# A change to a kernel

A Trainium2 kernel in raw Bass. Each change is traced through the code before it is run; then its result is given, and at the end why.

## The inputs

From the reference program:

~~~python
D_MODEL = 1024
BATCH = 1
SEQ = 256
DEPTH = 1
MEM_LEN = 256
CONV_CH = D_MODEL
CONV_K = 31
DIFF_HEADS = D_MODEL // 128
DIFF_HEAD_DIM = 64
DIFF_V_DIM = 2 * DIFF_HEAD_DIM
DIFF_WIDTH = DIFF_HEADS * DIFF_V_DIM
X_HEADS = 4
X_HEAD_DIM = D_MODEL // X_HEADS
X_WIDTH = X_HEADS * X_HEAD_DIM
N_BRANCH = 3
Q_BLOCK = 128
IN_SIZES = (
    2 * CONV_CH,
    CONV_CH,
    DIFF_WIDTH,
    DIFF_WIDTH,
    DIFF_WIDTH,
    DIFF_WIDTH,
    X_WIDTH,
    X_WIDTH,
    N_BRANCH * D_MODEL,
)
IN_COLS = sum(IN_SIZES)
IN_SPLITS = tuple(int(c) for c in np.cumsum(IN_SIZES)[:-1])
D_MIX = D_MODEL
SB_HEADS = 8
SB_HEAD_DIM = 64
D_SB = SB_HEADS * SB_HEAD_DIM
D_RG = D_MIX - D_SB
RG_BLOCKS = 8
RG_BLOCK_DIM = D_RG // RG_BLOCKS
CONV_WIDTH = 4
RG_C = 8.0
D_IN_PROJ = 3 * D_SB + 2 * D_RG
PEER_HEADS = 8
PEER_N_KEYS = 128
PEER_N_EXPERTS = PEER_N_KEYS * PEER_N_KEYS
PEER_D_KEY = 256
PEER_HALF = PEER_D_KEY // 2
PEER_TOPK = 16
TOKEN_CHUNK = 128
EPS = 1e-6
def setup_inputs(seed=0):
    out = dict(first_inputs(seed))
    for name, value in second_inputs(seed + 1).items():
        if name != "x":
            out[name + "_2"] = value
    return out
def setup_inputs(seed=0):
    import zlib
    import numpy as np
    out = dict(_drawn_inputs(seed))
    spreads = {}
    factors = {'mem_norm_g': 7.937,
     'conv_dw_b': 3.051,
     'conv_ln_g': 2.833,
     'conv_ln_b': 5.416,
     'diff_qn_g': 2.732,
     'diff_kn_g': 2.849,
     'lambda_q2': 200.0,
     'x_qn_g': 8.0,
     'x_kn_g': 8.0,
     'q_norm_2': 5.853,
     'k_norm_2': 5.684,
     'rg_b_a_2': 37.653,
     'rg_b_x_2': 23.326,
     'out_norm_sb_2': 12.649,
     'out_norm_rg_2': 13.187,
     'norm_ffn_2': 12.388,
     'lambda_q1': 3.922,
     'diff_subln_g': 3.641}
    for name, (base, spread) in spreads.items():
        noise = np.random.default_rng([zlib.crc32(name.encode()), seed]).standard_normal(out[name].shape)
        drawn = base * np.exp(spread * noise) if base else spread * noise
        out[name] = __import__('jax').numpy.asarray(drawn.astype(out[name].dtype))
    for name, factor in factors.items():
        out[name] = (out[name] * factor).astype(out[name].dtype)
    return out
~~~

## The kernel

This version passes the check below. Parts that the changes do not touch are left out, as marked.

~~~python
from contextlib import ExitStack
from functools import partial
from itertools import chain
import concourse.bass as bass
from concourse import mybir
P = 128
F32 = mybir.dt.float32
F32R = mybir.dt.float32r
U32 = mybir.dt.uint32
ALU = mybir.AluOpType
ACT = mybir.ActivationFunctionType
AX = mybir.AxisListType.X
LN = "natural_log"
LN_EXP, EXP_TANH = "natural_log_exp_and_others", "exp_and_others"
SQRT, GELU_TANH = "sqrt_and_others", "gelu_apprx_tanh_and_others"
T = 256
TT = T // P
D = 1024
KT = D // P
SLOT = 512
PIECE = 256
PIECES = SLOT // PIECE
# ... lines 23 to 34 left out
RG_WIDTH = 4
# ... lines 36 to 63 left out
    def mark(self, kind, key=None, *others, by=1):
        value = self.values[kind] = self.values.get(kind, 0) + by
        for name in (("#" + kind, value), (kind, key), *others):
            self.names[name] = kind, value
        return self.sem(kind), by
# ... lines 69 to 73 left out
class Ring:
# ... lines 75 to 77 left out
    def take(self, use, place=None):
        i = self.n % len(self.buffers) if place is None else place
        self.n = i + 1
        self.place[use], self.prior[use], self.holder[i] = i, self.holder[i], use
        return self.buffers[i]
    def ap(self, use):
        return self.buffers[self.place[use]]
    def free(self, use):
        prior = self.prior[use]
        return None if prior is None else (self.name + " free", prior)
# ... lines 88 to 101 left out
class Slot:
    def __init__(self, name, w, column, pair, token_major, order):
        self.name, self.w, self.column, self.pair = name, w, column, pair
        self.token_major, self.order, self.pieces = token_major, order, []
def weight_slots():
    COL_CGATE, COL_Q, COL_K, COL_V = 2 * D, 3 * D, 4 * D, 5 * D
    COL_DGATE, COL_XQ, COL_XGATE, COL_MERGE = 6 * D, 7 * D, 8 * D, 9 * D
    LATE_FIRST = [4, 5, 6, 7, 0, 1, 2, 3]
    slots, slot = [], {}
    def add_slots(pair, *made, token_major=False, order=range(KT)):
        for name, w, column in made:
            slot[name] = Slot(name, w, column, pair, token_major, list(order))
            slots.append(slot[name])
    for i in range(2):
        add_slots("x", (f"ua{i}", "w_in", i * SLOT), (f"ub{i}", "w_in", D + i * SLOT))
# ... lines 117 to 124 stand in the diff
              token_major=True)
    add_slots("x", *((f"{g}{i}", "w_in", c + i * SLOT) for g, c in (
        ("dg", COL_DGATE), ("xg", COL_XGATE)) for i in range(2)))
    add_slots("diff", *((f"dp{i}", "w_diff_proj", i * SLOT) for i in range(2)),
              token_major=True)
    add_slots("x", *((f"cg{i}", "w_in", COL_CGATE + i * SLOT) for i in range(2)))
    add_slots("xg", *((f"xp{i}", "w_x_proj", i * SLOT) for i in range(2)),
              token_major=True)
    add_slots("conv", *((f"cp{i}", "w_conv_proj", i * SLOT) for i in range(2)),
              token_major=True)
    add_slots("y", *((f"o{i}", "w_out", i * SLOT) for i in range(2)), token_major=True)
    add_slots("b2", ("xr", "w_in_2", 3 * D_SB), ("q2", "w_in_2", 0), ("k2", "w_in_2", D_SB),
              ("g2", "w_in_2", 3 * D_SB + D_RG))
    add_slots("b2", ("v2", "w_in_2", 2 * D_SB), token_major=True)
# ... lines 139 to 149 left out
def build(nc, known, x, mem, vectors, weights, rg_w_a, rg_w_x, norm_ffn, sub_keys_t, experts,
          out):
    with ExitStack() as ctx:
# ... lines 153 to 157 left out
        mark, now, at = marks.mark, marks.now, marks.at
# ... lines 159 to 167 left out
        work = Ring("work", [work_two[:, 0:4 * T], work_one[:, :], work_two[:, 4 * T:8 * T]])
        probs = Ring("probs", [sb(f"probs{i}", [2, 384]) for i in range(2)])
        probs_t = Ring("probs_t", [early_small[:, 640 + i * 512:1152 + i * 512] for i in range(2)])
        ident, ones, ones64, later = (sb(n, [P]) for n in (
# ... lines 172 to 185 left out
        units = Ring("unit", [psum(f"unit{i}", 1024) for i in range(3)])
# ... lines 187 to 189 left out
        def tm(b):
            return b[:, :].rearrange("p (t c) -> p t c", t=TT)
        def tiles4(ap):
            return ap.rearrange("p (j t) -> p j t", j=4)
        def flat(ap):
            return ap.rearrange("p k t -> p (k t)")
        def v(name, i=0, n=1):
            first = VECTOR_AT[name][0]
# ... lines 198 to 203 stand in the diff
            return ap[:, :, i * SLOT:(i + 1) * SLOT]
        EPS6, EPS5, ONE = (col[:, i:i + 1] for i in range(3))
        LAM = col[:, 8:9]
        used = [12]
        def cols(n):
            used[0] += n
            return col[:, used[0] - n:used[0]]
# ... lines 211 to 216 stand in the diff
        rg_u, rg_z, rg_z2, rg_acc, neg4sp = (cols(RG_TILES) for _ in range(5))
        half_ba, half_bx = cols(RG_TILES), cols(RG_TILES)
        late = cols(D_SB // P + RG_TILES + KT)
        sb_gain, rg_gain, ffn_gain_cm = late[:, 0:4], late[:, 4:8], late[:, 8:16]
        mix_inv = cols(2 * TT)
        rg_inv, sb_inv = ([mix_inv[:, TT * i + t:TT * i + t + 1] for t in range(TT)]
                          for i in range(2))
        x_tm, mem_tm = tm(big[3]), tm(big[7])
        x_in, mem_in, out_tm = (a.rearrange("(t p) c -> p t c", p=P) for a in (x, mem, out))
        q_cm, k_cm, v_tm = cm(big[0]), cm(big[1]), tm(big[2])
        xq_cm, xk_cm, xv_tm = cm(big[4]), cm(big[5]), tm(big[6])
        conv_places = [big[3][:, i * T:(i + 1) * T] for i in range(2)]
        merge = [tm(big[1]), tm(big[2]), tm(big[7])]
# ... lines 230 to 267 left out
        slots, slot, pieces = weight_slots()
# ... lines 269 to 275 left out
        for use in ("x sq0", "x sq1", "lambda", "th0", "th1", "mem sq0", "mem sq1", "q0", "k0",
                    "q1", "k1", "xq0", "xq1", "xk0", "xk1", "dn0", "dn1", "dg0", "dg1", "xg0",
# ... lines 278 to 280 left out
            work.take(use)
        for use in (*(f"d{h}" for h in range(DIFF_HEADS)), *(f"x{h}" for h in range(X_HEADS))):
            probs.take(use)
            probs_t.take(use)
        HEAD_NORMS = {}
        for i in range(2):
            for name, dst, gain, per_head, dim in (
                    ("q", q_cm, qg, 1, DIFF_HEAD_DIM),
                    ("k", k_cm, v("diff_kn_g"), 1, DIFF_HEAD_DIM),
# ... lines 290 to 295 stand in the diff
        early_space.close()
        waiting_raw = [sb(f"w_waiting{i}", [KT, PIECE]) for i in range(2)]
        raw = Ring("raw", [*w_raw, *waiting_raw, cm(big[4]), cm(early_small)])
        for p in range(PIECES_ALL):
            raw.take(p, p % 2 if p < FIRST_UNDER else p - FIRST_UNDER)
            split.take(p, None if p < FIRST_UNDER else 0)
        load_order = [*range(FIRST_UNDER), FIRST_UNDER + 4, FIRST_UNDER + 5, FIRST_UNDER,
                      FIRST_UNDER + 2, FIRST_UNDER + 3, FIRST_UNDER + 1]
        second_pair = ("piece", max(p for p in range(FIRST_UNDER) if split.place[p] == 1))
        RAW_FREE = {FIRST_UNDER + 4: ("rg out", None), FIRST_UNDER + 5: ("normed", "k2"),
                    FIRST_UNDER + 2: second_pair, FIRST_UNDER + 3: second_pair}
        rows = [sb(f"row{i}", [2 * D])[:, :] for i in range(4)]
        rows = [flat(conv_in[:, :, :])[:, 0:2 * D], big[2][:, :], big[0][:, :], big[1][:, :],
# ... lines 309 to 316 left out
        heads = [(t, h) for i in range(4) for t in range(TT) for h in (2 * i, 2 * i + 1)]
# ... lines 318 to 336 left out
        def pe(e):
            W = Reached(at)
            def products(s, part):
# ... lines 340 to 351 left out
                for a, b in tiles:
                    if s.token_major:
                        k, here, to = (s.order[part * KT // PIECES + a], slice(b * P, (b + 1) * P),
# ... lines 355 to 358 left out
                    else:
                        k, here, to = (s.order[b], slice(a * P, (a + 1) * P),
# ... lines 361 to 385 left out
            def turn_half(pair, src, half, ready, place=None):
                name = f"{pair} turn{half}"
                unit = units.take(name, place)
                for bank in range(2):
                    for wait in W(*ready, units.free(name), ("ident", None)):
                        e.wait_ge(*wait)
                    for j in range(2):
                        k = 4 * half + 2 * bank + j
                        for t in range(TT):
                            to = (2 * bank + j) * T + t * P
                            m = e.transpose(unit[:, to:to + P], src[:, t, k * P:(k + 1) * P],
                                            ident[:, :])
                    m.then_inc(*mark("turned", (pair, 2 * half + bank)))
# ... lines 399 to 402 left out
            def head_sums(name, place=None):
                sq, unit = work.ap(name), units.take(name + " sums", place)
                for wait in W(("sq", name), units.free(name + " sums"), ("const", None)):
                    e.wait_ge(*wait)
                per_head, dim = HEAD_NORMS[name][2:]
                weights = ones64 if dim == 64 else ones
                if per_head == 1:
                    for g in range(2):
                        m = e.matmul(unit[:, g * 512:(g + 1) * 512], weights[:, :],
                                     sq[:, g * 512:(g + 1) * 512], start=True, stop=True)
                else:
                    for g in range(2):
                        for j in range(2):
                            a = 2 * g + j
# ... lines 417 to 422 stand in the diff
                for wait in W(("sq", name), units.free(name + " sums")):
                    e.wait_ge(*wait)
                for g in range(2):
                    m = e.matmul(unit[:, g * 512:(g + 1) * 512], ones[:, :],
                                 sq[:, g * 512:(g + 1) * 512], start=True, stop=True)
                m.then_inc(*mark("sums", name))
            def diff_scores(h):
                unit = units.take(f"d{h}")
                for wait in W(("normed", f"q{h // 4}"), ("normed", f"k{h // 4}"),
                              units.free(f"d{h}")):
                    e.wait_ge(*wait)
                for m in range(2):
                    part = slice(64 * m, 64 * m + 64)
# ... lines 436 to 440 left out
            def diff_turn(h):
                bank, p = banks.take(f"d{h} turn"), probs.ap(f"d{h}")
                for wait in W(("probs", f"d{h}"), banks.free(f"d{h} turn")):
# ... lines 444 to 456 left out
            def cross_scores(h):
                unit = units.take(f"x{h}")
                for wait in W(("normed", f"xq{h // 2}"), ("normed", f"xk{h // 2}"),
# ... lines 460 to 467 left out
            def cross_turn(h):
                bank, p = banks.take(f"x{h} turn"), flat(probs.ap(f"x{h}")[:, :, :])
                for wait in W(("probs", f"x{h}"), banks.free(f"x{h} turn")):
# ... lines 471 to 499 left out
            def sb_logits(g, place):
# ... lines 501 to 506 left out
                for m in range(2):
                    to = slice(512 * m + t * one_tile, 512 * m + (t + 1) * one_tile)
# ... lines 509 to 511 left out
                for wait in W(("normed", "q2"), ("normed", "k2")):
                    e.wait_ge(*wait)
                for kt in range(t + 1):
                    for n, i in enumerate(some):
                        for m in range(2):
                            part = slice(64 * m, 64 * m + 64)
                            to = 512 * m + kt * 256 + n * P
# ... lines 519 to 606 left out
            def turn_tile(t, place):
                name = f"h3 turn{t}"
                unit = units.take(name, place)
                for wait in W(("x2", t), units.free(name), ("ident", None)):
                    e.wait_ge(*wait)
                for half in range(2):
# ... lines 613 to 615 left out
                    m.then_inc(*mark("turned", ("h3", t, half)))
# ... lines 617 to 624 left out
            def turn_queries(t):
                bank = banks.take(("turn queries", t))
                for wait in W(("queries_tm", t), banks.free(("turn queries", t)), ("ident", None)):
# ... lines 628 to 658 left out
            turn_input("x", x_tm)
            for s in slots[:4]:
                project(s)
            pending = None
            for n, s in enumerate(attention):
                if s.name == "v0":
                    turn_input("mem", mem_tm)
# ... lines 666 to 672 stand in the diff
                pending = s.name if s.name in HEAD_NORMS else {10: "dn0", 12: "dn1"}.get(n)
                if 0 <= n - 5 < DIFF_HEADS - 1:
                    diff_values(n - 5)
                if 0 <= n - 4 < DIFF_HEADS:
                    diff_turn(n - 4)
                if 0 <= n - 3 < DIFF_HEADS:
                    diff_scores(n - 3)
# ... lines 680 to 757 left out
        def act(e):
            W = Reached(at)
            held = [None]
            def table(*sets):
                if held[0] not in sets:
                    e.preload_act_table_set(sets[0])
                    held[0] = sets[0]
            def hi(p):
                if p < PIECES_ALL:
                    before_it = split.prior[p]
# ... lines 768 to 770 left out
                    e.copy(split.ap(p)[0][:, :, :], raw.ap(p)[:, :, :]).then_inc(*mark("hi", p))
            def first_hi(half):
# ... lines 773 to 775 left out
                e.copy(split.ap(0)[0][:, k, :], w_raw[0][:, k, :]).then_inc(
# ... lines 777 to 782 left out
            def inverse_rms(name, src, ready):
                halves, ss = inv_rms[name]
                junk = work.ap(f"{name} sq1")
                for half in range(2):
# ... lines 787 to 789 left out
                    i = e.activation(junk[:, c], src[:, 1, c], ACT.Square,
                                     accum_out=halves[:, half, 1:2])
# ... lines 792 to 795 left out
                e.activation(ss, ss, ACT.Sqrt, bias=EPS6, scale=1.0 / D).then_inc(
                    *mark("root", name))
            def scale_tokens(name, dst, src):
                for half in range(2):
# ... lines 800 to 802 left out
                    e.activation(dst[:, 1, c], src[:, 1, c], ACT.Copy,
                                 scale=inv_rms[name][1][:, 1:2]).then_inc(
                        *mark("scaled_act", (name, half), ("scaled", name, half, 1)))
            def turn_input(pair, gain=None, ahead_of=(None, None), halves=range(2)):
                in_hi = pairs.ap(pair)[0]
                for half in halves:
# ... lines 809 to 811 left out
                    for bank in range(2):
                        k0 = 4 * half + 2 * bank
                        for wait in W(("turned", (pair, 2 * half + bank)), pairs.free(pair),
# ... lines 815 to 821 left out
                        else:
                            for j in range(2):
                                to = (2 * bank + j) * T
                                e.activation(in_hi[:, k0 + j, :], unit[:, to:to + T], ACT.Copy,
                                             scale=v(gain, k0 + j)).then_inc(
                                    *mark("in_hi", (pair, k0 + j)))
            def tile_squares_b2(half):
# ... lines 829 to 831 left out
                e.activation(work.ap("b2 sq1")[:, c], x_res[:, 1, c], ACT.Square,
                             accum_out=inv_rms["b2"][0][:, half, 1:2]).then_inc(
                    *mark("tile squares", half, *([("squares", "b2")] if half else [])))
            def split_input(pair, src, ready, quarters=range(4)):
                for i in quarters:
# ... lines 837 to 839 left out
                    e.copy(pairs.ap(pair)[0][:, k, :], src[:, k, :]).then_inc(
                        *mark("in_hi", (pair, 2 * i)))
            def head_copy(name):
                dst = HEAD_NORMS[name][0]
                for wait in W(("slot", name)):
                    e.wait_ge(*wait)
                e.copy(dst, tiles4(units.ap(name)[:, :])).then_inc(
                    *mark("copied", name, ("unit free", name)))
                head_squares(name)
            def head_squares(name):
                dst = HEAD_NORMS[name][0]
                for wait in W(("copied", name), work.free(name)):
# ... lines 852 to 857 stand in the diff
                for wait in W(("sums", name)):
                    e.wait_ge(*wait)
                e.activation(sq[:, 0:n], unit[:, 0:n], ACT.Ln, bias=EPS6,
                             scale=1.0 / mean_over).then_inc(
                    *mark("ln", name, ("unit free", name + " sums")))
            def inverse_root(name, n, mean_over):
                sq = work.ap(name)
                log_mean(name, n, mean_over)
                table(EXP_TANH)
                for wait in W(("ln", name)):
                    e.wait_ge(*wait)
                e.activation(sq[:, 0:n], sq[:, 0:n], ACT.Exp, scale=-0.5).then_inc(
                    *mark("root", name))
            def head_logs(name):
                log_mean(name, 4 * T, SB_HEAD_DIM)
            def head_exps(name):
                table(EXP_TANH)
                for wait in W(("ln", name)):
                    e.wait_ge(*wait)
                e.activation(work.ap(name)[:, :], work.ap(name)[:, :], ACT.Exp, scale=-0.5).then_inc(
                    *mark("root", name))
            def rg_tanh(i):
                dst, bias = ((gate_r, half_ba), (gate_i, half_bx))[i]
# ... lines 881 to 884 left out
                for j in range(RG_TILES):
                    a = e.activation(dst[:, j, :], unit[:, j * T:(j + 1) * T], ACT.Tanh, scale=0.5,
                                     bias=bias[:, j:j + 1])
                a.then_inc(*mark("gates", i, ("unit free", f"rg{i}")))
            def head_root(name):
                per_head, dim = HEAD_NORMS[name][2:]
                inverse_root(name, 4 * T // per_head, dim)
            def values_copy(name, dst):
                for wait in W(("slot", name)):
                    e.wait_ge(*wait)
                e.copy(dst, tm(units.ap(name))).then_inc(
                    *mark("values", name, ("unit free", name)))
            def diff_exps(h):
# ... lines 898 to 901 left out
                for i, c in ((0, slice(0, 256)), (2, slice(256, 384))):
                    for m in range(2):
                        a = e.activation(p[:, m, c], p[:, m, c], ACT.Exp,
                                         bias=few[:, i + m:i + m + 1],
                                         accum_out=few[:, 4 + i + m:5 + i + m])
                a.then_inc(*mark("exps", f"d{h}"))
            def diff_turned(h):
                for wait in W(("probs_turned", f"d{h}"), probs_t.free(f"d{h}")):
                    e.wait_ge(*wait)
                e.copy(probs_t.ap(f"d{h}")[:, 0:384], banks.ap(f"d{h} turn")[:, 0:384]).then_inc(
                    *mark("probs_t", f"d{h}", ("bank free", f"d{h} turn")))
            def diff_attended(h):
                for wait in W(("mixed", f"d{h}")):
                    e.wait_ge(*wait)
                e.copy(q_cm[:, h, :], banks.ap(f"d{h} values")[:, 0:256]).then_inc(
                    *mark("attended", f"d{h}", ("bank free", f"d{h} values")))
            def diff_norm_squares(i):
                for wait in W(("attended", f"d{4 * i + 3}"), work.free(f"dn{i}")):
                    e.wait_ge(*wait)
                e.activation(tiles4(work.ap(f"dn{i}")[:, :]), half_of(q_cm, i),
                             ACT.Square).then_inc(*mark("sq", f"dn{i}"))
            def cross_exps(h):
# ... lines 924 to 928 left out
                for qt in range(TT):
                    c = slice(qt * T, (qt + 1) * T)
                    a = e.activation(p[:, c], unit[:, c], ACT.Exp, bias=few[:, qt:qt + 1],
                                     accum_out=few[:, 4 + qt:5 + qt])
                a.then_inc(*mark("exps", f"x{h}", ("unit free", f"x{h}")))
            def cross_turned(h):
                for wait in W(("probs_turned", f"x{h}"), probs_t.free(f"x{h}")):
                    e.wait_ge(*wait)
                e.copy(probs_t.ap(f"x{h}")[:, :], banks.ap(f"x{h} turn")[:, :]).then_inc(
# ... lines 938 to 944 left out
            def half_tanh(name):
# ... lines 946 to 948 left out
                e.activation(work.ap(name)[:, :], units.ap(name)[:, :], ACT.Tanh,
                             scale=0.5).then_inc(*mark("tanh", name))
            def conv_silu(half):
# ... lines 952 to 954 left out
                e.activation(tiles4(work.ap(f"z{half}")[:, :]), half_of(conv_acc, half), ACT.Tanh,
                             scale=2.0).then_inc(*mark("tanh", f"z{half}"))
            def sb_logs(g):
                ln, z = sb_logs_at[g], units.ap(f"sb{g}")[:, :]
                table(LN_EXP)
                for wait in W(("logits", f"sb{g}"), ("turned", ("b2", 3)), ("logits", "rg1")):
                    e.wait_ge(*wait)
                e.activation(ln, z, ACT.Abs).then_inc(*mark("act_step"))
                e.wait_ge(*at(now("act_step"))[1:])
                e.activation(ln, ln, ACT.Exp, scale=-1.0).then_inc(*mark("act_step"))
                e.wait_ge(*at(now("act_step"))[1:])
                e.activation(ln, ln, ACT.Ln, bias=ONE).then_inc(*mark("sb_ln", g))
            def sb_exp(g):
# ... lines 968 to 971 left out
                e.activation(lb, lb, ACT.Exp).then_inc(*mark("sb weights", g))
# ... lines 973 to 988 left out
            def mix_squares(name, src, ready):
# ... lines 990 to 992 left out
                e.activation(work.ap(name)[:, 0:n].rearrange("p (j t) -> p j t", j=4), src,
                             ACT.Square).then_inc(*mark("sq", name))
            def mix_root(t):
# ... lines 996 to 1000 left out
                e.activation(dst, src, ACT.Sqrt, bias=EPS6, scale=1.0 / D_SB).then_inc(
                    *mark("root", f"mix{t}", ("bank free", f"mix sums{t}")))
            def tile_squares(t):
# ... lines 1004 to 1006 left out
                e.activation(h3[:, t, :], x_res[:, t, :], ACT.Square, accum_out=ss).then_inc(
                    *mark("squares", ("h3", t)))
            def tile_root(t):
# ... lines 1010 to 1013 left out
                e.activation(ss, ss, ACT.Sqrt, bias=EPS6, scale=1.0 / D).then_inc(
                    *mark("root", ("h3", t)))
            def turned_tile(t):
                here, unit = slice(t * P, (t + 1) * P), units.ap(f"h3 turn{t}")
                for half in range(2):
                    for wait in W(("turned", ("h3", t, half)), pairs.free("h3")):
# ... lines 1020 to 1024 left out
            def first_queries_copy(t):
# ... lines 1026 to 1028 left out
                e.copy(here, tiles4(banks.ap(("first queries", t))[:, :])).then_inc(
                    *mark("queries_tm", t, ("bank free", ("first queries", t))))
            def turned_queries_copy(t):
# ... lines 1032 to 1034 left out
                e.copy(here, tiles4(banks.ap(("turn queries", t))[:, :])).then_inc(
                    *mark("queries", (0, t), ("bank free", ("turn queries", t))))
            def score_copies(i, tiles=range(TT)):
                for t in tiles:
# ... lines 1039 to 1042 left out
                    e.activation(scores[t, i],
                                 banks.ap(("score", i, t))[:, :].rearrange(
                                     "p (s n) -> p s n", s=4), ACT.Copy,
                                 scale=inv_rms["h3"][1][:, t:t + 1]).then_inc(
                        *mark("side_ready", (i, t), ("bank free", ("score", i, t))))
            def queries_copy(i):
                for t in range(TT):
# ... lines 1050 to 1052 left out
                    e.copy(queries[:, :, c], tiles4(units.ap(f"pq{i}")[:, :])[:, :, c]).then_inc(
                        *mark("queries", (i, t), *([("unit free", f"pq{i}")] if t else [])))
            def choose_exp(head):
# ... lines 1056 to 1059 left out
                e.activation(weight[t][:, h * PEER_TOPK:(h + 1) * PEER_TOPK], best, ACT.Exp,
                             bias=lowest[t][:, h:h + 1],
                             accum_out=total[t][:, h:h + 1]).then_inc(*mark("pick_exps", head))
            def spread_value(g):
# ... lines 1064 to 1074 left out
                e.activation(diag_places[g % 12], ident[:, :], ACT.Copy, scale=here).then_inc(
# ... lines 1076 to 1083 left out
            for wait in W(("pool consts", None), ("ident", None)):
                e.wait_ge(*wait)
            e.copy(ident_r[:, :], ident[:, :])
            e.copy(mask_r[:, :], mask).then_inc(*mark("mask_r"))
            e.dma_start(mem_tm, mem_in).then_inc(*mark("load_mem", None, ("loaded", "mem"), by=16))
# ... lines 1089 to 1091 left out
            e.activation(lam_dots, lam_dots, ACT.Exp).then_inc(*mark("lam_exps"))
            for s in slots[:4]:
                ahead(s)
                if s.name[:2] == "ub":
                    i = int(s.name[2])
                    table(EXP_TANH)
                    for wait in W(("slot", s.name), work.free(f"th{i}")):
                        e.wait_ge(*wait)
                    e.activation(work.ap(f"th{i}")[:, :], units.ap(s.name)[:, :], ACT.Tanh,
                                 scale=0.5).then_inc(
                        *mark("tanh", s.name, ("unit free", s.name)))
            pending = None
            for n, s in enumerate(attention):
                name = s.name
                if name == "v0":
                    turn_input("mem", "mem_norm_g")
                exps = []
                if 0 <= n - 4 < DIFF_HEADS:
# ... lines 1110 to 1120 stand in the diff
                    values_copy(name, v_tm[:, :, i * SLOT:(i + 1) * SLOT])
                elif name[:2] == "xv":
                    i = int(name[2])
                    values_copy(name, xv_tm[:, :, i * SLOT:(i + 1) * SLOT])
                else:
                    i = int(name[1])
                    if i == 0:
                        diff_attended(DIFF_HEADS - 1)
                        diff_norm_squares(1)
                    table(EXP_TANH)
                    for wait in W(("slot", name), ("attended", f"d{DIFF_HEADS - 1}")):
                        e.wait_ge(*wait)
# ... lines 1133 to 1139 stand in the diff
                pending = name if name in HEAD_NORMS else {10: "dn0", 12: "dn1"}.get(n)
                if 0 <= n - 5 < DIFF_HEADS - 1:
                    diff_attended(n - 5)
                if 0 <= n - 4 < DIFF_HEADS:
                    diff_turned(n - 4)
                if n == 10:
                    diff_norm_squares(0)
# ... lines 1147 to 1160 left out
            e.activation(work.ap("mean")[:, 0:T], units.ap("mean")[:, 0:T], ACT.Copy,
                         scale=1.0 / D).then_inc(*mark("mean", None, ("unit free", "mean")))
# ... lines 1163 to 1166 left out
            for half in range(2):
                for wait in W(("centred", None), work.free(f"var{half}")):
                    e.wait_ge(*wait)
                e.activation(tiles4(work.ap(f"var{half}")[:, :]), half_of(conv_acc, half),
                             ACT.Square).then_inc(*mark("sq", f"var{half}"))
# ... lines 1172 to 1176 left out
            e.activation(work.ap("rs")[:, 0:T], units.ap("variance")[:, 0:T], ACT.Sqrt, bias=EPS5,
                         scale=1.0 / D).then_inc(*mark("root", "rs", ("unit free", "variance")))
# ... lines 1179 to 1203 left out
            e.activation(inv_rms["b2"][1], inv_rms["b2"][1], ACT.Sqrt, bias=EPS6,
                         scale=1.0 / D).then_inc(*mark("root", "b2"))
            for wait in W(("inverse", "b2"), ("squares", "b2")):
                e.wait_ge(*wait)
            for t in range(TT):
                a = e.activation(b2_scales[:, t * P:(t + 1) * P], ident[:, :], ACT.Copy,
                                 scale=inv_rms["b2"][1][:, t:t + 1])
# ... lines 1211 to 1226 left out
            e.activation(rg_u, rg_u, ACT.Exp, scale=-1.0).then_inc(*mark("lam_exp"))
# ... lines 1228 to 1233 left out
            e.copy(b2_inv, banks.ap("b2 inv")[:, 0:T]).then_inc(
# ... lines 1235 to 1242 left out
            for j in range(RG_TILES):
# ... lines 1244 to 1246 left out
                e.activation(decay[:, j, :], gate_r[:, j, :], ACT.Exp, scale=by,
                             bias=by).then_inc(*mark("act_step"))
# ... lines 1249 to 1256 left out
            e.activation(gate_r, gate_r, ACT.Sqrt).then_inc(*mark("root", "rest"))
# ... lines 1258 to 1263 left out
            for wait in W(("g2 scaled", None)):
# ... lines 1265 to 1311 left out
            for g in range(ALL_PICKS):
# ... lines 1313 to 1324 left out
                for t in range(TT):
                    if g == min(final_pick[t] + 7, ALL_PICKS - 1):
                        for wait in W(("y_out", (t, 1))):
                            e.wait_ge(*wait)
                        e.dma_start(out_tm[:, t, SLOT:D], x_res[:, t, SLOT:D]).then_inc(
                            *mark(f"out{t}1", by=16))
        def dve(e):
# ... lines 1332 to 1349 left out
            def convolve_some(n, taps=taps):
                for _ in range(min(n, len(taps))):
# ... lines 1352 to 1355 left out
                    for wait in W(("tap", t, k - 1) if k else ("u", t // 4), ("gains", None)):
# ... lines 1357 to 1370 left out
            def inverse_rms(name, src, ready):
# ... lines 1372 to 1385 left out
                for wait in W(("root", name)):
# ... lines 1387 to 1396 left out
            def turn_input(pair, gain=None, ahead_of=(None, None), halves=range(2)):
                in_hi, in_lo = pairs.ap(pair)
                for half in halves:
# ... lines 1400 to 1402 left out
                    for bank in range(2):
# ... lines 1404 to 1406 left out
                        if gain is None:
                            for wait in W(("in_hi", (pair, k0))):
                                e.wait_ge(*wait)
                            turned = unit[:, bank * 512:(bank + 1) * 512]
# ... lines 1411 to 1415 left out
                        else:
                            for wait in W(("in_hi", (pair, k0 + 1)), ("loaded", "vec")):
                                e.wait_ge(*wait)
                            for j in range(2):
                                to = (2 * bank + j) * T
# ... lines 1421 to 1434 left out
            def tile_squares_b2(half):
# ... lines 1436 to 1438 left out
                e.tensor_tensor_reduce(
                    out=work.ap("b2 sq0")[:, c], in0=x_res[:, 0, c], in1=x_res[:, 0, c], scale=1.0,
                    scalar=0.0, op0=ALU.mult, op1=ALU.add,
                    accum_out=inv_rms["b2"][0][:, half, 0:1]).then_inc(
                    *mark("tile squares dve", half, *([("work free", "b2 sq0")] if half else [])))
            def scale_slot(name, dst, kind, *done):
                for wait in W(("slot", name), ("b2 inv", None)):
                    e.wait_ge(*wait)
                e.tensor_tensor(dst, tiles4(units.ap(name)[:, :]), b2_inv4, ALU.mult).then_inc(
                    *mark(kind, name, ("unit free", name), *done))
            def head_scale(name):
                dst, gain, per_head, _ = HEAD_NORMS[name]
                n = 4 * T // per_head
                for wait in W(("root", name), ("gains", None)):
                    e.wait_ge(*wait)
                for j in range(per_head):
                    part = dst[:, j:4:per_head, :]
                    i = e.scalar_tensor_tensor(
                        out=part, in0=part, scalar=gain[:, j:j + 1],
# ... lines 1458 to 1463 stand in the diff
                    e.wait_ge(*wait)
                e.scalar_tensor_tensor(out=o, in0=o, scalar=subln_g,
                                       in1=tiles4(work.ap(name)[:, :]), op0=ALU.mult,
                                       op1=ALU.mult).then_inc(
                    *mark("normed", name, ("work free", name)))
            def diff_tops(h):
                name = f"d{h}"
# ... lines 1471 to 1488 left out
            def diff_probs(h):
# ... lines 1490 to 1493 left out
                for wait in W(("exps", name)):
# ... lines 1495 to 1520 left out
            def cross_probs(h):
                name = f"x{h}"
                p, sums = flat(probs.ap(name)[:, :, :]), softmax_small[h % 2][:, 4:6]
                for wait in W(("exps", name)):
# ... lines 1525 to 1533 left out
            def gate_slot(name, o, ready):
# ... lines 1535 to 1542 left out
                e.tensor_tensor(o, o, tiles4(g), ALU.mult).then_inc(
# ... lines 1544 to 1556 left out
            def square_sum():
                a, b = (work.ap(f"var{half}")[:, :] for half in range(2))
                for wait in W(("sq", "var0"), ("sq", "var1")):
# ... lines 1560 to 1613 left out
            def mix_inverse(t):
                here = mix_inv[:, 3:4] if t else mix_inv[:, 0:3]
                for wait in W(("root", f"mix{t}")):
# ... lines 1617 to 1643 left out
            def tile_inverse(t):
                ss = inv_rms["h3"][1][:, t:t + 1]
                for wait in W(("root", ("h3", t))):
                    e.wait_ge(*wait)
                e.reciprocal(ss, ss).then_inc(*mark("inverse", ("h3", t)))
            def normed_tile(t):
                for wait in W(("inverse", ("h3", t)), ("ffn gain", None)):
# ... lines 1651 to 1654 left out
            def top(values, out_s, out_i, eights, *ready):
                for n in eights:
                    c = slice(8 * n, 8 * n + 8)
                    for wait in W(now("choose") if "choose" in marks.values else ("sq", "mix sB"), *ready):
# ... lines 1659 to 1752 left out
            def dot_product(g):
# ... lines 1754 to 1757 left out
                e.tensor_tensor_reduce(
                    out=row_u, in0=h3[:, t, :], in1=row_u, scale=1.0, scalar=0.0, op0=ALU.mult,
                    op1=ALU.add, accum_out=dot[t][:, n:n + 1]).then_inc(*mark("dot", g))
# ... lines 1761 to 1818 left out
            s.then_inc(*mark("gains"))
            for s in slots[:4]:
                ahead(s, convolve=0)
                if s.name[:2] == "ub":
# ... lines 1823 to 1825 left out
                    e.scalar_tensor_tensor(
                        out=conv_in[:, 4 * i:4 * i + 4, CONV_K - 1:],
                        in0=tiles4(work.ap(f"th{i}")[:, :]), scalar=1.0,
                        in1=tiles4(units.ap(f"ua{i}")[:, :]), op0=ALU.add, op1=ALU.mult).then_inc(
                        *mark("u", i, ("unit free", f"ua{i}"), ("work free", f"th{i}")))
            pending = None
            for n, s in enumerate(attention):
                if s.name == "v0":
                    turn_input("mem", "mem_norm_g")
                norms = []
                if 0 <= n - 4 < DIFF_HEADS:
# ... lines 1837 to 1847 stand in the diff
                pending = s.name if s.name in HEAD_NORMS else {10: "dn0", 12: "dn1"}.get(n)
                if 0 <= n - 3 < DIFF_HEADS:
                    diff_tops(n - 3)
                if 0 <= n - 11 < X_HEADS:
                    cross_tops(n - 11)
            convolve_some(len(taps))
            ahead(slot["dg0"])
            gate_slot("dg0", half_of(q_cm, 0), ("normed", "dn0"))
            ahead(slot["dg1"], convolve=4, taps=shared_taps)
            gate_slot("dg1", half_of(q_cm, 1), ("normed", "dn1"))
# ... lines 1858 to 1874 left out
            for wait in W(("root", "rs")):
# ... lines 1876 to 1935 left out
            for wait in W(("root", "b2")):
# ... lines 1937 to 2008 left out
            for wait in W(now("rg_step"), ("root", "rest")):
# ... lines 2010 to 2078 left out
        def pool(e):
            W = Reached(at)
            def convolve(tiles):
                for k in range(POOL_TAPS if tiles[0] == SHARED_TILE else CONV_K):
                    for t, product in zip(tiles, conv_places):
# ... lines 2084 to 2086 left out
                        if k == 0:
                            for wait in W(("u", t // 4), ("gains", None), ("in_lo", "x", KT - 1)):
# ... lines 2089 to 2237 left out
    for _ in range(2):
# ... lines 2239 to 2245 left out
~~~

## The check

Each version is built for the chip and then run in the instruction-level simulator with its race detector on. The run must end, and the outputs must be finite and agree with the reference within bounds. A version can fail by a data race, a semaphore race, a deadlock, NaN or inf, wrong values, a read of memory that it has not written, or a refusal by the build. The simulator fills memory that was never written with NaN and refuses most reads of bytes that still belong to an earlier tile.

## Change 1, to the kernel above

~~~diff
--- before.py
+++ after.py
@@ -117,8 +117,10 @@
     for i in range(2):
         add_slots("x", (f"q{i}", "w_in", COL_Q + i * SLOT), (f"k{i}", "w_in", COL_K + i * SLOT))
         add_slots("x", (f"v{i}", "w_in", COL_V + i * SLOT), token_major=True)
-    add_slots("x", *((f"xq{i}", "w_in", COL_XQ + i * SLOT) for i in range(2)))
-    add_slots("mem", *((f"xk{i}", "w_mem_kv", i * SLOT) for i in range(2)))
+    add_slots("x", *((f"xq{i}", "w_in", COL_XQ + i * SLOT) for i in range(2)),
+              token_major=True)
+    add_slots("mem", *((f"xk{i}", "w_mem_kv", i * SLOT) for i in range(2)),
+              token_major=True)
     add_slots("mem", *((f"xv{i}", "w_mem_kv", D + i * SLOT) for i in range(2)),
               token_major=True)
     add_slots("x", *((f"m{i}", "w_in", COL_MERGE + i * SLOT) for i in range(6)),
@@ -198,6 +200,8 @@
             return vec[:, first + i:first + i + n]
         def by_tokens(piece):
             return flat(piece[:, :, :]).rearrange("p (k n) -> p k n", n=SLOT)
+        def tm_half(ap):
+            return flat(ap).rearrange("p (t c) -> p t c", t=TT)
         def half_of(ap, i):
             return ap[:, 4 * i:4 * i + 4, :]
         def columns_of(ap, i):
@@ -211,6 +215,7 @@
         inv_rms = {name: (cols(2 * TT).rearrange("p (h t) -> p h t", h=2), cols(TT))
                    for name in ("x", "mem", "b2", "h3")}
         lam_dots = cols(2)
+        head_rms = cols(2 * TT)
         qg, subln_g, xq_g, q2_g = cols(1), cols(1), cols(2), cols(1)
         half_dw = v("conv_dw", 0, KT * CONV_K)
         softmax_small = [cols(16) for _ in range(2)]
@@ -290,6 +295,7 @@
                     ("xq", xq_cm, xq_g, 2, X_HEAD_DIM),
                     ("xk", xk_cm, v("x_kn_g", 0, 2), 2, X_HEAD_DIM)):
                 HEAD_NORMS[f"{name}{i}"] = half_of(dst, i), gain, per_head, dim
+        BY_TOKENS = ("xq0", "xq1", "xk0", "xk1")
         HEAD_NORMS["q2"] = q2_cm, q2_g, 1, SB_HEAD_DIM
         HEAD_NORMS["k2"] = k2_cm, v("k_norm_2"), 1, SB_HEAD_DIM
         FIRST_UNDER = slot["pq1"].pieces[0]
@@ -417,6 +423,16 @@
                             m = e.matmul(unit[:, g * T:(g + 1) * T], weights[:, :],
                                          sq[:, a * T:(a + 1) * T], start=j == 0, stop=j == 1)
                 m.then_inc(*mark("sums", name))
+            def head_turn(name):
+                src, unit = tm_half(HEAD_NORMS[name][0]), units.take(name + " turn")
+                for wait in W(("scaled heads", name), units.free(name + " turn")):
+                    e.wait_ge(*wait)
+                for j in range(4):
+                    for t in range(TT):
+                        to = j * T + t * P
+                        m = e.transpose(unit[:, to:to + P], src[:, t, j * P:(j + 1) * P],
+                                        ident[:, :])
+                m.then_inc(*mark("turned heads", name))
             def diff_norm_sums(i):
                 name = f"dn{i}"
                 sq, unit = work.ap(name), units.take(name + " sums")
@@ -666,7 +682,9 @@
                 project(s)
                 if s.name == "m0":
                     diff_values(DIFF_HEADS - 1)
-                if pending in HEAD_NORMS:
+                if pending in BY_TOKENS:
+                    head_turn(pending)
+                elif pending in HEAD_NORMS:
                     head_sums(pending)
                 elif pending:
                     diff_norm_sums(int(pending[2:]))
@@ -852,6 +870,43 @@
                     e.wait_ge(*wait)
                 e.activation(tiles4(work.ap(name)[:, :]), dst, ACT.Square).then_inc(
                     *mark("sq", name))
+            def head_copy_by_tokens(name):
+                dst = tm_half(HEAD_NORMS[name][0])
+                for wait in W(("slot", name)):
+                    e.wait_ge(*wait)
+                e.copy(dst, tm(units.ap(name))).then_inc(
+                    *mark("copied", name, ("unit free", name)))
+                dim = HEAD_NORMS[name][3]
+                before_it = BY_TOKENS.index(name) - 1
+                for wait in W(("copied", name), work.free(name),
+                              ("scaled heads", BY_TOKENS[before_it]) if before_it >= 0 else None):
+                    e.wait_ge(*wait)
+                for t in range(TT):
+                    for h in range(SLOT // dim):
+                        c = slice(h * dim, (h + 1) * dim)
+                        i = 2 * t + h
+                        a = e.activation(work.ap(name)[:, i * dim:(i + 1) * dim], dst[:, t, c],
+                                         ACT.Square, accum_out=head_rms[:, i:i + 1])
+                a.then_inc(*mark("sq", name, ("work free", name)))
+            def head_roots_by_tokens(name):
+                table(LN_EXP)
+                for wait in W(("sq", name)):
+                    e.wait_ge(*wait)
+                e.activation(head_rms, head_rms, ACT.Ln, bias=EPS6,
+                             scale=1.0 / HEAD_NORMS[name][3]).then_inc(*mark("ln", name))
+                for wait in W(("ln", name)):
+                    e.wait_ge(*wait)
+                e.activation(head_rms, head_rms, ACT.Exp, scale=-0.5).then_inc(
+                    *mark("root", name))
+            def head_gains(name):
+                dst, gain, per_head, _ = HEAD_NORMS[name]
+                unit = tiles4(units.ap(name + " turn")[:, :])
+                for wait in W(("turned heads", name), ("gains", None)):
+                    e.wait_ge(*wait)
+                for j in range(per_head):
+                    a = e.activation(dst[:, j:4:per_head, :], unit[:, j:4:per_head, :], ACT.Copy,
+                                     scale=gain[:, j:j + 1])
+                a.then_inc(*mark("normed", name, ("unit free", name + " turn")))
             def log_mean(name, n, mean_over):
                 sq, unit = work.ap(name), units.ap(name + " sums")
                 table(LN)
@@ -1110,11 +1165,15 @@
                     exps.append(partial(diff_exps, n - 4))
                 if 0 <= n - 12 < X_HEADS:
                     exps.append(partial(cross_exps, n - 12))
+                if pending in BY_TOKENS:
+                    exps.insert(0, partial(head_roots_by_tokens, pending))
                 ahead(s, between=exps)
                 if n == 0:
                     inverse_rms("mem", mem_tm, lambda half: ("loaded", "mem"))
                     scale_tokens("mem", mem_tm, mem_tm)
-                if name in HEAD_NORMS:
+                if name in BY_TOKENS:
+                    head_copy_by_tokens(name)
+                elif name in HEAD_NORMS:
                     head_copy(name)
                 elif name[0] == "v":
                     i = int(name[1])
@@ -1133,7 +1192,9 @@
                     e.activation(columns_of(merge[i // 2], i % 2), tm(units.ap(name)),
                                  ACT.Tanh, scale=0.5).then_inc(
                         *mark("merge", i, ("unit free", name)))
-                if pending in HEAD_NORMS:
+                if pending in BY_TOKENS:
+                    head_gains(pending)
+                elif pending in HEAD_NORMS:
                     head_root(pending)
                 elif pending:
                     inverse_root(pending, 4 * T, P)
@@ -1458,6 +1519,13 @@
                         in1=work.ap(name)[:, 0:n].rearrange("p (g t) -> p g t", t=T),
                         op0=ALU.mult, op1=ALU.mult)
                 i.then_inc(*mark("normed", name, ("work free", name)))
+            def head_scale_by_tokens(name):
+                dim = HEAD_NORMS[name][3]
+                dst = flat(HEAD_NORMS[name][0]).rearrange("p (i c) -> p i c", c=dim)
+                for wait in W(("root", name)):
+                    e.wait_ge(*wait)
+                e.tensor_tensor(dst, dst, head_rms.unsqueeze(2).to_broadcast(
+                    [P, 4 * T // dim, dim]), ALU.mult).then_inc(*mark("scaled heads", name))
             def diff_norm_scale(name):
                 o = half_of(q_cm, int(name[2]))
                 for wait in W(("root", name), ("gains", None)):
@@ -1837,11 +1905,15 @@
                     norms.append(partial(diff_probs, n - 4))
                 if 0 <= n - 12 < X_HEADS:
                     norms.append(partial(cross_probs, n - 12))
+                if pending in BY_TOKENS:
+                    norms.insert(0, partial(head_scale_by_tokens, pending))
                 ahead(s, between=norms, convolve=3 if n < 4 else 2 if n < 16 else 4)
                 if n == 0:
                     inverse_rms("mem", mem_tm, lambda half: ("loaded", "mem"))
                     scale_tokens("mem", mem_tm, mem_tm)
-                if pending in HEAD_NORMS:
+                if pending in BY_TOKENS:
+                    pass
+                elif pending in HEAD_NORMS:
                     head_scale(pending)
                 elif pending:
                     diff_norm_scale(pending)
~~~

### Trace

1. The hunks in order.
   - `weight_slots`: xq0, xq1, xk0 and xk1 become `token_major=True`, which changes piece layout and product shape.
   - `tm_half`: views a [P,4,256] half as [P,2,512].
   - `head_rms = cols(4)`: four new fp32 columns of `col`.
   - `BY_TOKENS`: the four names.
   - PE `head_turn`: takes unit `name + " turn"`, does eight transposes, marks "turned heads". It replaces `head_sums` for these names.
   - ACT `head_copy_by_tokens`: marks "copied" and "sq", with aliases "unit free" and "work free".
   - ACT `head_roots_by_tokens`: marks "ln" and "root".
   - ACT `head_gains`: marks "normed", with alias "unit free".
   - ACT loop: roots go inside `ahead`; copy and gains are chosen by name.
   - DVE `head_scale_by_tokens`: marks "scaled heads". DVE `head_scale` is skipped for these names.

2. Slot indices in `attention`, from `weight_slots`: q0 0, k0 1, v0 2, q1 3, k1 4, v1 5, xq0 6, xq1 7, xk0 8, xk1 9, xv0 10, xv1 11, m0 12. The slots are thus handled as pending at n = 7, 8, 9 and 10.

3. Does the token layout fit the destination? `half_of(xq_cm, i)` is [P,4,256], flat 1024, so `tm_half` gives t in 0..1 and c in 0..511. `e.copy(dst, tm(units.ap(name)))` copies [P,2,512] from a 1024-wide unit. The shapes agree.

4. Do squares and scale use one index? First trip t=0, h=0: i=0, c 0..255, flat 0..255. Middle t=1, h=0: i=2, flat 512..767. Last t=1, h=1: i=3, flat 768..1023. DVE's view `"p (i c) -> p i c"` with c=256 has chunk i at 256*i, the same. `head_rms.unsqueeze(2)` broadcasts [P,4] to [P,4,256]. It closes.

5. Transposes: j=0, t=0 writes unit 0..127; j=3, t=1 writes 896..1023. Each 128-column output stays within one 512-column bank. The input is fp32 SBUF and the output is fp32 PSUM. Partition c of output j is channel 128j+c, as `tiles4` expects. The gain for j in {0,2} is column 0 and for {1,3} column 1, since a head is two tiles. This is the channel-major form that `cross_scores` used.

6. Can `head_rms` be overwritten early? xq1's squares wait `("scaled heads", "xq0")`. In the ACT loop at n=7, roots of xq0 are issued in `ahead` before `head_copy_by_tokens("xq1")`. DVE's scale is inside its own `ahead` and needs only "root". Squares to Ln waits "sq", Ln to Exp waits "ln", and DVE waits "root". Ordered.

7. Work ring: the junk goes to `work.ap(name)` after `work.free(name)`, and "work free" is an alias of "sq". Afterwards only `head_rms` is used, so releasing the buffer there is sound. Unit ring: PE takes a turn unit where it took a sums unit, and `head_gains` gives "unit free" for exactly `name + " turn"`. The gains wait "turned heads", issued in PE iteration n after `project(s)`. No cycle arises among these by themselves.

8. Which semaphore does each new mark raise? `mark` has `value = self.values[kind] = self.values.get(kind, 0) + by`, then `self.names[name] = kind, value`, and returns `self.sem(kind), by`. There is no engine in the key: a kind is one semaphore, with targets counted in tracing order. Sharing a kind between engines therefore mixes their counts. "copied", "sq", "ln" and "root" are marked here by ACT only, "scaled heads" by DVE only, "turned heads" by PE only. "normed" is different: `head_scale` and `diff_norm_scale` mark it on DVE, while `head_gains` now marks it on ACT. Existing code keeps such pairs apart by kind with an alias, as in `mark("tile squares", ...)` against `mark("tile squares dve", ...)`.

9. Which numbers result? The engine functions stand in the order `pe`, `act`, `dve`, `pool`. If traced so, ACT's four calls give xq0=1, xq1=2, xk0=3, xk1=4. DVE's then give q0=5, k0=6, q1=7, k1=8, and dn0, dn1, q2, k2 higher. The two build passes let PE know later names; they do not alter these counts.

10. Run time with those targets. DVE n=1 scales q0 and the semaphore is 1; n=2 scales k0 and it is 2. At n=3 pending is None, since v0 is not in `HEAD_NORMS`. PE at n=3 projects q1, then `diff_scores(0)` waits `("normed", "q0")` at 5 and `("normed", "k0")` at 6. Could anything else lift the count to 5? The next DVE increment is q1 at n=4, which needs "root" q1, which needs PE's `head_sums("q1")` at n=4, behind the blocked wait. ACT's first increment is `head_gains("xq0")` at n=7, needing PE's `head_turn("xq0")`, also behind it. The count stays at 2 and PE waits for ever. `W = Reached(at)` cannot drop the wait, because no printed earlier PE wait reaches that kind.

11. Does the other tracing order rescue it? With DVE first, q0..k1 are 1..4, dn0, dn1 are 5, 6, and q2, k2 are 7, 8 at least, so xq0 is at least 9. `cross_scores(0)` would then wait for a count that includes q2 and k2, whose slots PE projects much later. That also stalls. The block registration line is left out, but either order ends the same way.

12. Would a semaphore race be met before the stall? The fault is a mixed-engine semaphore. In the order of step 10, however, the first wait with a wrong target is never satisfied, and only DVE, in its own order, has raised "normed" by then. No ACT increment runs. A detector that objects to two writers statically could name it a semaphore race instead; that is the less likely report.

13. Remaining places: `head_rms` adds 16 bytes per partition to `col`, whose width is in left-out lines, so no sum can be formed. PE's `products` branches on `s.token_major` and is partly left out. ACT reading PSUM with a [P,1] scale is legal. DVE's in-place multiply has SBUF operands and a step-0 broadcast input only.

14. Weighing: the layout and ring arithmetic hold. The certain fault is "normed" being counted for both ACT and DVE, which moves q0's target to 5 while only two increments can occur. The forecast is a hang at PE's first `diff_scores`, with a semaphore race report as the alternative.

Verdict before the run: it deadlocks (chance of passing: 4 in 100).

### Result

The version deadlocked.

~~~text
DeadlockException: Deadlock detected!
simulate(): machine quiescent with 19 timeline(s) still parked — deadlock:
  Core 0: DVE waits for PE, PE waits for ACT, ACT waits for DVE.
  Core 0: DVE is stuck at I-7074 (EventSemaphore, just before 
~~~

## Why change 1 failed

Another version passed the same check. Against the failing version:

~~~diff
--- before.py
+++ after.py
@@ -906,7 +906,8 @@
                 for j in range(per_head):
                     a = e.activation(dst[:, j:4:per_head, :], unit[:, j:4:per_head, :], ACT.Copy,
                                      scale=gain[:, j:j + 1])
-                a.then_inc(*mark("normed", name, ("unit free", name + " turn")))
+                a.then_inc(*mark("gained", name, ("normed", name),
+                                ("unit free", name + " turn")))
             def log_mean(name, n, mean_over):
                 sq, unit = work.ap(name), units.ap(name + " sums")
                 table(LN)
~~~

`mark` keys its semaphore and its running count by kind alone: `value = self.values[kind] = self.values.get(kind, 0) + by`. `head_gains`, on ACT, marks "normed", a kind that DVE's `head_scale` and `diff_norm_scale` also raise. If the engines are traced in the printed order, ACT's four calls take values 1 to 4, so q0 becomes 5 and k0 becomes 6.

At n=3 PE's `diff_scores(0)` waits for those targets, while DVE has raised the count only to 2. ACT's first increment comes at n=7 and needs PE's `head_turn("xq0")`, behind the blocked wait. DVE then likely waits in `diff_tops(0)` for PE's scores, and ACT in `diff_exps(0)` for DVE. That is the printed cycle; the message names no semaphore, so the exact waits are likely.

The repair marks "gained" and keeps `("normed", name)` as an alias. ACT gets its own semaphore, q0 and k0 return to 1 and 2, and lookups by name still resolve. It cures the fault. In the kernel before the change the printed "normed" marks are all on DVE. The rule comes from the code. On a chip the same unreachable target would leave PE waiting: the Trainium skill's page on debugging hangs lists unsatisfiable semaphore waits as a cause.

The trace in hindsight. The forecast was right, and by the real cause. Step 8 found the shared kind; steps 9 and 10 carried it to the stall, and the recounted targets 5 and 6 against a count of 2 hold.

Step 11 reaches its stall, but the target it names does not prove it: xq0's target 9 could be met by q0 to k1, four ACT marks and dn0. It is xk0's target, 11 or more, for which `cross_scores(0)` also waits, that exceeds the 10 available before q2. That order was not run.

Steps 9 to 11 rested on left-out lines for tracing order, the two passes and `Reached`. The printed cycle, PE waiting for ACT, fits step 10. The message closes the doubt of step 12: the run reported a deadlock and no semaphore race. The repaired version's pass closes the space doubt of step 13.

To carry over. When work moves to another engine under an existing `mark` kind, list every engine that marks that kind and recount the targets in tracing order against the increments that can occur before each wait. Keep one kind per engine and carry the old name as an alias.
